# A change to a kernel

A Trainium2 kernel in raw Bass. Each change is traced through the code before it is run; then its result is given, and at the end why.

## The inputs

From the reference program:

~~~python
D_MODEL = 1024
BATCH = 1
SEQ = 1024
DEPTH = 1
DEC_BATCH = 1
DEC_SEQ = 512
PAST_LEN = 128
MIX_WIDTH = D_MODEL
POOL_WIDTH = MIX_WIDTH // 2
HG_WIDTH = MIX_WIDTH - POOL_WIDTH
POOL_WINDOWS = (2, 4, 8, 16)
POOL_GROUPS = len(POOL_WINDOWS)
POOL_GROUP_DIM = POOL_WIDTH // POOL_GROUPS
HG_EXPAND = 128
HG_HEADS = HG_WIDTH // HG_EXPAND
HG_DK = HG_EXPAND
HG_DV = HG_WIDTH // HG_HEADS
CHUNK = 16
IN_COLS = POOL_WIDTH + 5 * HG_WIDTH
N_GROUPS = 4
EXPERTS_PER_GROUP = 8
N_EXPERTS = N_GROUPS * EXPERTS_PER_GROUP
TOP_K = 2
D_EXPERT = D_MODEL // 2
EXPERT_BLOCK = 128
EPS = 1e-6
kernel_name = 'hybrid_pool_hgrn2_hiermoe_encoder'
_drawn_inputs = setup_inputs
def setup_inputs(seed: int = 0) -> dict:
    key = jax.random.key(seed)
    ks = jax.random.split(key, 20)
    def nrm(k, shape, scale):
        return jax.random.normal(k, shape, jnp.float32) * scale
    return {
        'x_prompt': nrm(ks[0], (BATCH, SEQ, D_MODEL), 1.0),
        'x_sample': nrm(ks[1], (DEC_BATCH, DEC_SEQ, D_MODEL), 1.0),
        'w_in': nrm(ks[2], (DEPTH, D_MODEL, IN_COLS), D_MODEL ** -0.5),
        'w_out': nrm(ks[3], (DEPTH, MIX_WIDTH, D_MODEL), MIX_WIDTH ** -0.5),
        'pool_w': nrm(ks[4], (DEPTH, POOL_GROUPS, POOL_GROUP_DIM, POOL_GROUP_DIM), POOL_GROUP_DIM ** -0.5),
        'pool_scale': 1.0 + nrm(ks[5], (DEPTH, POOL_WIDTH), 0.02),
        'hg_lb_fwd': nrm(ks[6], (DEPTH + 1, HG_WIDTH), 0.5),
        'hg_lb_bwd': nrm(ks[7], (DEPTH + 1, HG_WIDTH), 0.5),
        'hg_norm_gain': 1.0 + nrm(ks[8], (DEPTH, HG_DV), 0.02),
        'norm_mix': 1.0 + nrm(ks[9], (DEPTH, D_MODEL), 0.02),
        'norm_ffn': 1.0 + nrm(ks[10], (DEPTH, D_MODEL), 0.02),
        'router_group_w': nrm(ks[11], (DEPTH, D_MODEL, N_GROUPS), D_MODEL ** -0.5),
        'router_group_b': nrm(ks[12], (DEPTH, N_GROUPS), 0.01),
        'router_expert_w': nrm(ks[13], (DEPTH, D_MODEL, N_EXPERTS), D_MODEL ** -0.5),
        'router_expert_b': nrm(ks[14], (DEPTH, N_EXPERTS), 0.01),
        'expert_w1': nrm(ks[15], (DEPTH, N_EXPERTS, D_MODEL, D_EXPERT), D_MODEL ** -0.5),
        'expert_w3': nrm(ks[16], (DEPTH, N_EXPERTS, D_MODEL, D_EXPERT), D_MODEL ** -0.5),
        'expert_w2': nrm(ks[17], (DEPTH, N_EXPERTS, D_EXPERT, D_MODEL), D_EXPERT ** -0.5),
        'norm_final': 1.0 + nrm(ks[18], (D_MODEL,), 0.02),
    }
def setup_inputs(seed=0):
    import zlib
    import numpy as np
    out = dict(_drawn_inputs(seed))
    spreads = {}
    factors = {'pool_scale': 8.324,
     'hg_norm_gain': 11.744,
     'router_group_b': 15.991,
     'router_expert_b': 16.537,
     'norm_final': 8.404,
     'norm_ffn': 3.816}
    for name, (base, spread) in spreads.items():
        noise = np.random.default_rng([zlib.crc32(name.encode()), seed]).standard_normal(out[name].shape)
        drawn = base * np.exp(spread * noise) if base else spread * noise
        out[name] = jnp.asarray(drawn.astype(out[name].dtype))
    for name, factor in factors.items():
        out[name] = (out[name] * factor).astype(out[name].dtype)
    return out
~~~

## The kernel

This version passes the check below. Parts that the changes do not touch are left out, as marked.

~~~python
import concourse.bass as bass
from concourse import mybir
from contextlib import ExitStack
P = 128
D = 1024
KT = D // P
T_PROMPT, T_SAMPLE = 1024, 512
T = T_PROMPT + T_SAMPLE
NT = T // P
GT = 512
NG = T // GT
BG = GT // P
HEADS = 4
SUB = 32
NSUB = P // SUB
WIDTH = 512
Q, FF, FB, OG, VAL = range(5)
SECTION_COLUMN = [1 * WIDTH, 2 * WIDTH, 3 * WIDTH, 5 * WIDTH, 4 * WIDTH]
SECTIONS = len(SECTION_COLUMN)
UNITS = SECTIONS * NG
POOLS = 4
POOL_UNITS = POOLS * NG
WINDOWS = (2, 4, 8, 16)
PAD = 8
POOL_W = T + 4 * PAD
EPS = 1e-6
FWD, BWD = 0, 1
STEPS = [(BWD, 2), (BWD, 1), (BWD, 0), (FWD, 0), (FWD, 1), (FWD, 2)]
NEW_SEQUENCE = {(BWD, 2), (BWD, 1), (FWD, 0), (FWD, 2)}
NS = len(STEPS)
BEFORE, PER_STEP = 3, 2
assert BEFORE + NS * PER_STEP == UNITS
W_LOADS = [(), (0,), (), (1,), (2,), (3, 4)]
N_GROUPS, PER_GROUP = 4, 8
NE = N_GROUPS * PER_GROUP
NLOG = N_GROUPS + NE
FE = 512
FT = FE // P
MAX_BLOCKS = (2 * T + NE * (P - 1)) // P
MIN_BLOCKS = 2 * T // P
SLOTS = MAX_BLOCKS * P
C_MIX, C_SCALE, C_GAIN, C_LB = 0, KT, KT + POOLS, KT + POOLS + 1
C_N = C_LB + 4 * HEADS
R_FFN, R_FINAL, R_BIAS = 0, D, 2 * D
R_N = 2 * D + NLOG
def pool_column(t):
    return PAD + t + (2 * PAD if t >= T_PROMPT else 0)
def static(i, value):
    return isinstance(i, int) and i == value
def trunk_program(nc, x_all, w_in, w_out, pool_w, cols, rows, inv_count, router_w,
                  w1, w3, w2, out):
    f32, i32, u32 = mybir.dt.float32, mybir.dt.int32, mybir.dt.uint32
    ALU, ACT, AX = mybir.AluOpType, mybir.ActivationFunctionType, mybir.AxisListType
    ds = bass.ds
    def scratch(name, shape, dt=f32):
        return nc.dram_tensor(name, shape, dt, kind="Internal").ap()
    u_dram = scratch("u_dram", (HEADS * SECTIONS * P, T))
    mix_dram = scratch("mix_dram", (KT * P, T))
    x1_dram = scratch("x1_dram", (T, D))
    xn_dram = scratch("xn_dram", (T, D))
    y_dram = scratch("y_dram", (SLOTS, D))
    always, mixing = ExitStack(), ExitStack()
    def sb(stack, name, shape, dt=f32):
        return stack.enter_context(nc.sbuf_tensor(name, shape, dt))
    with always:
        def sem(name):
            return always.enter_context(nc.semaphore(name))
        bank = [always.enter_context(nc.psum_tensor(f"bank{i}", [P, 512], f32)) for i in range(8)]
# ... lines 69 to 71 left out
        eps_col = sb(always, "eps_col", [P, 1])
        ss = sb(always, "ss", [P, 2])
        rstd = sb(always, "rstd", [P, 2])
# ... lines 75 to 86 left out
        LW = NSUB * (P + SUB)
# ... lines 88 to 109 left out
        zeros = sb(mixing, "zeros", [P, D])
# ... lines 111 to 115 left out
        mixing.pop_all().close()
        experts, projecting, blockwise = ExitStack(), ExitStack(), ExitStack()
        rowc = sb(experts, "rowc", [P, R_N])
        w1t = sb(experts, "w1t", [P, 2, KT, FE])
        w3t = sb(experts, "w3t", [P, 2, KT, FE])
        w2t = sb(experts, "w2t", [P, 2, FT, D])
        logits = sb(experts, "logits", [P, NT, NLOG])
        gate = sb(experts, "gate", [P, NT, 2])
        slot_of = sb(experts, "slot_of", [P, 2, NT], i32)
        token_of = sb(experts, "token_of", [P, MAX_BLOCKS + 1], i32)
        expert_of = sb(experts, "expert_of", [P, MAX_BLOCKS + 1], i32)
        blocks_over = sb(experts, "blocks_over", [P, 1], i32)
        wout = sb(projecting, "wout", [P, KT, D])
        mixt = sb(projecting, "mixt", [P, 2, KT, P])
# ... lines 130 to 135 left out
        group_rank = sb(blockwise, "group_rank", [P, N_GROUPS])
        expert_rank = sb(blockwise, "expert_rank", [P, NE])
        token_id = sb(blockwise, "token_id", [P, NT])
        lane = sb(blockwise, "lane", [P, P])
        before = sb(blockwise, "before", [P, P])
        masked = sb(blockwise, "masked", [P, NT, NE])
        pick = [sb(blockwise, f"pick{j}", [P, NT, NE]) for j in range(2)]
# ... lines 143 to 146 left out
        offset = sb(blockwise, "offset", [P, NT + 1, NE])
        bcount = sb(blockwise, "bcount", [P, NE])
        bend = sb(blockwise, "bend", [P, NE])
        bcmp = sb(blockwise, "bcmp", [P, (MAX_BLOCKS + 1) * NE])
        bsum = sb(blockwise, "bsum", [P, MAX_BLOCKS + 1])
        where = sb(blockwise, "where", [P, 2, NT])
        whole = sb(blockwise, "whole", [P, 3, 2 * NT], i32)
        parts = sb(blockwise, "parts", [P, 2, 2 * NT])
        hot = sb(blockwise, "hot", [P, 2, P])
        hotb = sb(blockwise, "hotb", [P, 2, MAX_BLOCKS + 1])
        gidx = sb(blockwise, "gidx", [P, 2, 2], i32)
        xg = sb(blockwise, "xg", [P, 2, D])
        xgT = sb(blockwise, "xgT", [P, KT, P])
        sil = sb(blockwise, "sil", [P, FE])
        hid = sb(blockwise, "hid", [P, FE])
        hidT = sb(blockwise, "hidT", [P, FT, P])
        yst = sb(blockwise, "yst", [P, 2, D])
        ya = sb(blockwise, "ya", [P, 2, 2, D])
        blockwise.pop_all().close()
        experts.pop_all().close()
        consts_ready = sem("consts_ready")
        cols_loaded = sem("cols_loaded")
        x_loaded = [sem(f"x_loaded{s}") for s in range(2)]
        y_zeroed = sem("y_zeroed")
        rms_ready = sem("rms_ready")
        rstd_ready = sem("rstd_ready")
        xs_ready = sem("xs_ready")
# ... lines 174 to 227 left out
        hot_ready = sem("hot_ready")
        hot_used = sem("hot_used")
        routed = sem("routed")
        gidx_ready = sem("gidx_ready")
        pool_turn = sem("pool_turn")
        xg_loaded = [sem(f"xg_loaded{s}") for s in range(2)]
# ... lines 234 to 236 left out
        xgT_ready = sem("xgT_ready")
        xgT_copied = sem("xgT_copied")
# ... lines 239 to 243 left out
        hidT_copied = sem("hidT_copied")
        y_ready = sem("y_ready")
        y_copied = sem("y_copied")
        y_stored = [sem(f"y_stored{s}") for s in range(2)]
        cidx_ready = sem("cidx_ready")
        pair_loaded = [sem(f"pair_loaded{s}") for s in range(2)]
        xc_loaded = [sem(f"xc_loaded{s}") for s in range(2)]
        sum_ready = sem("sum_ready")
        rms3_ready = sem("rms3_ready")
        out_ready = sem("out_ready")
        out_stored = [sem(f"out_stored{s}") for s in range(2)]
        dve_step = sem("dve_step")
        act_step = sem("act_step")
        pool_step = sem("pool_step")
        PROJ = bank[0:3]
        TK, TV, KV, SC, OUT = bank[3:8]
        MS = TV
        CONSTS = 10
        def ge(eng, s, value):
            if not isinstance(value, int) or value > 0:
                eng.wait_ge(s, value)
        class Chain:
            def __init__(self, eng, s):
                self.eng, self.sem, self.base, self.n, self.off, self.per = eng, s, 0, 0, None, 0
            def value(self):
                return self.base + self.n if self.off is None else self.off * self.per + (self.base + self.n)
            def link(self, ins):
                ins.then_inc(self.sem, 1)
                self.n += 1
                self.eng.wait_ge(self.sem, self.value())
            def start(self):
                self.base, self.n = self.base + self.n, 0
            def enter(self, off, per):
                self.start()
                self.off, self.per = off, per
            def leave(self, iterations):
                assert self.n == self.per, (self.n, self.per)
                self.base, self.n, self.off = self.base + self.per * iterations, 0, None
# ... lines 282 to 293 left out
        def unit_number(h, u):
            return h * UNITS + (POOL_UNITS + u)
        def by_dve(u):
            return u // NG in (Q, OG)
# ... lines 298 to 303 left out
        def _(sp):
            def load_x(t, s):
                sp.dma_start(xin[:, s, :], x_all[ds(t * P, P), :]).then_inc(x_loaded[s], 16)
# ... lines 307 to 329 left out
            def recurrence_loads(h):
                for s in range(3):
                    sp.wait_ge(u_stored[s], h * (16 * SECTIONS) + 16 * SECTIONS)
                for n, (d, g) in enumerate(STEPS):
                    ge(sp, kT_ready, h * NS + (n - 1))
                    for j, sec in enumerate((Q, FF + d, VAL)[:3 if d == BWD else 2]):
                        sp.dma_start(rin[:, n % 2, j, :],
                                     u_dram[ds((h * SECTIONS + sec) * P, P), g * GT:(g + 1) * GT]
                                     ).then_inc(rin_loaded[n % 2], 16)
                    if d == BWD:
                        gg = NG - 1 - g
                        ge(sp, mix_ready, h * NG + (gg + 1 - NG))
                        sp.dma_start(ogate[:, gg, :],
                                     u_dram[ds((h * SECTIONS + OG) * P, P), gg * GT:(gg + 1) * GT]
                                     ).then_inc(ogate_loaded[gg], 16)
                    for sec in (() if isinstance(h, int) and h >= HEADS - 2 else W_LOADS[n]):
                        sp.wait_ge(gemm_done, unit_number(h + 1, (sec + 1) * NG))
                        load_w(h * P + (SECTION_COLUMN[sec] + 2 * P), sec)
            recurrence_loads(0)
            with sp.Fori(1, HEADS - 2) as h:
                recurrence_loads(h)
            recurrence_loads(HEADS - 2)
            recurrence_loads(HEADS - 1)
            sp.wait_ge(y_zeroed, 16)
            for g in range(NG):
                sp.wait_ge(mix_stored[g], 16 * (POOLS + HEADS))
            sp.dma_start(wout[:, :, :], w_out.rearrange("(k p) n -> p k n", p=P)).then_inc(wout_loaded, 16)
            sp.dma_start(rw[:, :, :], router_w.rearrange("(k p) n -> p k n", p=P)).then_inc(wout_loaded, 16)
            sp.dma_start(rowc[:, :], rows).then_inc(wout_loaded, 16)
            def load_tile(t, s):
                sp.dma_start(mixt[:, s, :, :],
                             mix_dram[:, ds(t * P, P)].rearrange("(k p) n -> p k n", p=P)).then_inc(mixt_loaded[s], 16)
                sp.dma_start(xres[:, s, :], x_all[ds(t * P, P), :]).then_inc(xres_loaded[s], 16)
            def store_tile(t, s):
# ... lines 364 to 376 left out
            def load_expert(b, s):
                e = sp.value_load(expert_of[0:1, ds(b, 1)], min_val=0, max_val=NE - 1)
                if not isinstance(b, int):
                    sp.wait_ge(h1_ready, b - 1)
                sp.dma_start(w1t[:, s, :, :], w1[ds(e * D, D), :].rearrange("(k p) n -> p k n", p=P)
                             ).then_inc(w1_loaded[s], 16)
                if not isinstance(b, int):
                    sp.wait_ge(h3_ready, b - 1)
                sp.dma_start(w3t[:, s, :, :], w3[ds(e * D, D), :].rearrange("(k p) n -> p k n", p=P)
                             ).then_inc(w3_loaded[s], 16)
                if not isinstance(b, int):
                    sp.wait_ge(y_ready, 2 * b - 2)
                sp.dma_start(w2t[:, s, :, :], w2[ds(e * FE, FE), :].rearrange("(k p) n -> p k n", p=P)
                             ).then_inc(w2_loaded[s], 16)
# ... lines 391 to 393 left out
                for s in range(2):
                    with sp.If(2 * i + s < used):
                        load_expert(2 * i + s, s)
            def load_x1(t, s):
                if not isinstance(t, int):
                    sp.wait_ge(out_stored[s], 8 * t - 8 * s)
                sp.dma_start(xg[:, s, :], x1_dram[ds(t * P, P), :]).then_inc(xc_loaded[s], 16)
            sp.wait_ge(y_copied, 2 * used)
            load_x1(0, 0)
            load_x1(1, 1)
            with sp.Fori(1, NT // 2) as i:
                for s in range(2):
                    load_x1(2 * i + s, s)
            for s in range(2):
                sp.wait_ge(x1_stored[s], 8 * NT)
                sp.wait_ge(out_stored[s], 8 * NT)
        @block.gpsimd
        def _(pool):
            n = [0]
# ... lines 413 to 475 left out
                      allow_small_or_imprecise_dtypes=True)
            pool.iota(expert_rank[:, :], pattern=[[-1, NE]], base=NE, channel_multiplier=0,
                      allow_small_or_imprecise_dtypes=True)
            pool.iota(token_id[:, :], pattern=[[P, NT]], base=0, channel_multiplier=1,
                      allow_small_or_imprecise_dtypes=True)
            pool.iota(lane[:, :], pattern=[[1, P]], base=0, channel_multiplier=0,
                      allow_small_or_imprecise_dtypes=True)
            pool.affine_select(out=before[:, :], in_=ones[:, :], compare_op=ALU.is_gt, fill=0.0,
                               base=0, pattern=[[1, P]], channel_multiplier=-1).then_inc(ranks_ready, 1)
            pool.wait_ge(routed, 1)
            used = pool.value_load(blocks_over[0:1, 0:1], min_val=0, max_val=MAX_BLOCKS - MIN_BLOCKS) + MIN_BLOCKS
            def gather_rows(b, s):
                pool.wait_ge(gidx_ready, b + 1)
                pool.sem_inc(pool_turn, 1)
                pool.indirect_dma_start(out=xg[:, s, :], out_offset=None, in_=xn_dram[:, :],
                                        in_offset=bass.IndirectOffsetOnAxis(ap=gidx[:, s, 0:1], axis=0)
                                        ).then_inc(xg_loaded[s], 16)
            gather_rows(0, 0)
            gather_rows(1, 1)
            with pool.Fori(1, (MAX_BLOCKS + 1) // 2) as i:
                for s in range(2):
                    with pool.If(2 * i + s < used + 1):
                        gather_rows(2 * i + s, s)
            for s in range(2):
                pool.wait_ge(y_stored[s], 16 * ((used + (1 - s)) >> 1))
            pool.sem_inc(pool_turn, 1)
            def gather_pair(t, s):
                pool.wait_ge(cidx_ready, t + 1)
                pool.sem_inc(pool_turn, 1)
                for j in range(2):
                    pool.indirect_dma_start(out=ya[:, s, j, :], out_offset=None, in_=y_dram[:, :],
                                            in_offset=bass.IndirectOffsetOnAxis(ap=gidx[:, s, j:j + 1], axis=0)
                                            ).then_inc(pair_loaded[s], 16)
            with pool.Fori(0, NT // 2) as i:
                for s in range(2):
                    gather_pair(2 * i + s, s)
            pool.wait_ge(y_zeroed, 16)
        @block.scalar
        def _(act):
            chain = Chain(act, act_step)
            act.wait_ge(cols_loaded, 16)
            act.wait_ge(consts_ready, CONSTS)
            def normalise(t, s, i):
                act.wait_ge(x_loaded[s], i * 16 + 16)
                ge(act, xT_ready, 2 * t - 2)
                chain.link(act.activation(xs[:, s, :], xin[:, s, :], ACT.Square, accum_out=ss[:, s:s + 1]))
                act.activation(ss[:, s:s + 1], ss[:, s:s + 1], ACT.Sqrt, bias=eps_col[:, 0:1],
                               scale=1.0 / D).then_inc(rms_ready, 1)
                act.wait_ge(rstd_ready, t + 1)
                act.activation(xs[:, s, :], xin[:, s, :], ACT.Copy, scale=rstd[:, s:s + 1]).then_inc(xs_ready, 1)
# ... lines 526 to 530 left out
                for s in range(2):
                    normalise(2 * i + s, s, i)
            chain.leave(NT // 2 - 1)
            act.dma_start(y_dram[MIN_BLOCKS * P:SLOTS, :].rearrange("(b p) d -> p b d", p=P),
                          zeros[:, :].unsqueeze(1).to_broadcast([P, MAX_BLOCKS - MIN_BLOCKS, D])
                          ).then_inc(y_zeroed, 16)
            act.wait_ge(lbw_ready, 1)
            act.activation(lbw[:, :, :, :], lbw[:, :, :, :], ACT.Exp).then_inc(lbexp_ready, 1)
            def pool_outputs(c):
                for g in range(NG):
                    act.wait_ge(py_ready, c * NG + g + 1)
                    ge(act, mix_stored[g], 16 * c)
                    act.activation(mixst[:, g, :], bank[3 + g][:, :], ACT.Copy,
                                   scale=colc[:, C_SCALE + c:C_SCALE + c + 1]).then_inc(pmix_ready, 1)
# ... lines 545 to 622 left out
            def square_sum(done, count, x, junk, signal):
                act.wait_ge(done, count)
                chain.link(act.activation(junk, x, ACT.Square, accum_out=ss[:, 0:1]))
                act.activation(ss[:, 1:2], ss[:, 0:1], ACT.Sqrt, bias=eps_col[:, 0:1],
                               scale=1.0 / D).then_inc(signal, 1)
# ... lines 628 to 655 left out
            def copy_xgT(b):
                for half in range(2):
                    act.wait_ge(xgT_ready, 2 * b + (half + 1))
                    act.activation(xgT[:, half * KT // 2:(half + 1) * KT // 2, :],
                                   bank[half][:, :].rearrange("p (k c) -> p k c", c=P),
                                   ACT.Copy).then_inc(xgT_copied, 1)
            def store_y(b, s):
                act.wait_ge(y_copied, 2 * b + 2)
                act.dma_start(y_dram[ds(b * P, P), :], yst[:, s, :]).then_inc(y_stored[s], 16)
            def expert_block(b, s):
                act.wait_ge(h1_ready, b + 1)
                ge(act, hid_ready, b)
                act.activation(sil[:, :], bank[2][:, :], ACT.Silu).then_inc(sil_ready, 1)
                copy_xgT(b + 1)
                if not static(b, 0):
                    store_y(b - 1, 1 - s)
            copy_xgT(0)
            expert_block(0, 0)
            with act.Fori(0, (MAX_BLOCKS - 1) // 2) as i:
                for s in (1, 0):
                    b = 2 * i + (2 - s)
                    with act.If(b < used):
                        expert_block(b, s)
            act.wait_ge(y_copied, 2 * used)
            for s in range(2):
                with act.If(((used + (1 - s)) & 1) < 1):
                    act.dma_start(y_dram[ds((used - 1) * P, P), :], yst[:, s, :]).then_inc(y_stored[s], 16)
            def finish(t, s):
                square_sum(sum_ready, t + 1, xg[:, s, :], ya[:, s, 0, :], rms3_ready)
                act.wait_ge(out_ready, t + 1)
                act.dma_start(out[ds(t * P, P), :], ya[:, s, 1, :]).then_inc(out_stored[s], 16)
            chain.start()
            with act.Fori(0, NT // 2) as i:
                chain.enter(i, 2)
                for s in range(2):
                    finish(2 * i + s, s)
            chain.leave(NT // 2)
        @block.vector
        def _(dve):
            chain = Chain(dve, dve_step)
# ... lines 696 to 754 left out
            def subs(x):
                return x[:, :].rearrange("p (s c) -> p s c", c=SUB)
# ... lines 757 to 912 left out
            BIG = 1.0e30
# ... lines 914 to 955 left out
            link(dve.memset(bcmp[:, 0:NE], 1.0))
            link(dve.tensor_tensor_scan(bend[:, :], bcmp[:, 0:NE], bcount[:, :], 0.0, ALU.mult, ALU.add))
            link(dve.tensor_scalar(blocks_over[:, :], bend[:, NE - 1:NE], -float(MIN_BLOCKS), None, ALU.add))
            nb = MAX_BLOCKS + 1
            bc3 = bcmp[:, :].rearrange("p (b e) -> p b e", e=NE)
            link(dve.tensor_tensor(bc3[:, :, :], bend[:, :].unsqueeze(1).to_broadcast([P, nb, NE]),
                                   lane[:, 0:nb].unsqueeze(2).to_broadcast([P, nb, NE]), ALU.is_le))
# ... lines 963 to 972 left out
                link(dve.tensor_tensor(masked[:, :, :], pick[j][:, :, :], slots[:, :, :], ALU.mult))
                link(dve.tensor_reduce(where[:, j, :], masked[:, :, :], axis=AX.X, op=ALU.add))
            flat = where[:, :, :].rearrange("p j t -> p (j t)")
            link(dve.tensor_copy(slot_of[:, :, :].rearrange("p j t -> p (j t)"), flat))
            link(dve.tensor_copy(whole[:, 0, :], flat))
            link(dve.tensor_single_scalar(whole[:, 1, :], whole[:, 0, :], 7, ALU.logical_shift_right))
            link(dve.tensor_single_scalar(whole[:, 2, :], whole[:, 0, :], P - 1, ALU.bitwise_and))
            link(dve.tensor_copy(parts[:, :, :], whole[:, 1:3, :]))
            for c in range(2 * NT):
                ge(dve, hot_used, c - 1)
                dve.tensor_scalar(hot[:, c % 2, :], lane[:, :], parts[:, 1, c:c + 1], None, ALU.is_equal)
                dve.tensor_scalar(hotb[:, c % 2, :], lane[:, 0:nb], parts[:, 0, c:c + 1],
                                  token_id[:, c % NT:c % NT + 1], ALU.is_equal, ALU.mult).then_inc(hot_ready, 1)
            dve.wait_ge(hot_used, 2 * NT)
            dve.tensor_copy(token_of[:, :], bank[2][:, 0:nb]).then_inc(routed, 1)
            dve.wait_ge(routed, 1)
            used = dve.value_load(blocks_over[0:1, 0:1], min_val=0, max_val=MAX_BLOCKS - MIN_BLOCKS) + MIN_BLOCKS
            def next_rows(b, s):
                if not isinstance(b, int):
                    dve.wait_ge(xg_loaded[s], b * 8 - 8 * s)
                    dve.wait_ge(xgT_ready, 2 * b - 2)
                dve.tensor_copy(gidx[:, s, 0:1], token_of[:, ds(b, 1)]).then_inc(gidx_ready, 1)
            def hidden(b):
                dve.wait_ge(sil_ready, b + 1)
                dve.wait_ge(h3_ready, b + 1)
                ge(dve, hidT_ready, b)
                dve.tensor_tensor(hid[:, :], sil[:, :], bank[3][:, :], ALU.mult).then_inc(hid_ready, 1)
            def copy_hidT(b):
                dve.wait_ge(hidT_ready, b + 1)
                dve.tensor_copy(hidT[:, :, :], bank[4][:, :].rearrange("p (k c) -> p k c", c=P)
                                ).then_inc(hidT_copied, 1)
            def copy_y(b, s):
                if not (isinstance(b, int) and b < 2):
                    dve.wait_ge(y_stored[s], b * 8 - 8 * s)
                for half in range(2):
                    dve.wait_ge(y_ready, 2 * b + (half + 1))
                    dve.tensor_copy(yst[:, s, half * 512:(half + 1) * 512],
                                    bank[5 + half][:, :]).then_inc(y_copied, 1)
            next_rows(0, 0)
            next_rows(1, 1)
            hidden(0)
            def expert_step(b, s):
                next_rows(b + 1, 1 - s)
                copy_hidT(b - 1)
                hidden(b)
                copy_y(b - 1, 1 - s)
            expert_step(1, 1)
            expert_step(2, 0)
            with dve.Fori(1, (MAX_BLOCKS - 1) // 2) as i:
                for s in (1, 0):
                    b = 2 * i + (2 - s)
                    with dve.If(b < used):
                        expert_step(b, s)
            dve.wait_ge(hidT_ready, used)
            dve.tensor_copy(hidT[:, :, :], bank[4][:, :].rearrange("p (k c) -> p k c", c=P)).then_inc(hidT_copied, 1)
            for s in range(2):
                with dve.If(((used + (1 - s)) & 1) < 1):
                    dve.wait_ge(y_stored[s], (used - 1) * 8 - 8 * s)
                    for half in range(2):
                        dve.wait_ge(y_ready, 2 * used - 1 + half)
                        dve.tensor_copy(yst[:, s, half * 512:(half + 1) * 512],
                                        bank[5 + half][:, :]).then_inc(y_copied, 1)
            def pair_rows(t, s):
                if not isinstance(t, int):
                    dve.wait_ge(pair_loaded[s], 16 * t - 16 * s)
                    dve.wait_ge(out_stored[s], 8 * t - 8 * s)
                dve.tensor_copy(gidx[:, s, :], slot_of[:, :, ds(t, 1)].rearrange("p j o -> p (j o)")
                                ).then_inc(cidx_ready, 1)
            def combine(t, s):
                dve.wait_ge(xc_loaded[s], 8 * t + (16 - 8 * s))
                dve.wait_ge(pair_loaded[s], 16 * t + (32 - 16 * s))
                acc = xg[:, s, :]
                g2 = gate[:, ds(t, 1), :].rearrange("p o j -> p (o j)")
                link(dve.scalar_tensor_tensor(out=acc, in0=ya[:, s, 0, :], scalar=g2[:, 0:1], in1=acc,
                                              op0=ALU.mult, op1=ALU.add))
                dve.scalar_tensor_tensor(out=acc, in0=ya[:, s, 1, :], scalar=g2[:, 1:2], in1=acc,
                                         op0=ALU.mult, op1=ALU.add).then_inc(sum_ready, 1)
                dve.wait_ge(rms3_ready, t + 1)
                link(dve.reciprocal(rstd[:, 0:1], ss[:, 1:2]))
                dve.scalar_tensor_tensor(out=ya[:, s, 1, :], in0=acc, scalar=rstd[:, 0:1],
                                         in1=rowc[:, R_FINAL:R_FINAL + D], op0=ALU.mult,
                                         op1=ALU.mult).then_inc(out_ready, 1)
            for s in range(2):
                dve.wait_ge(xg_loaded[s], 16 * ((used + (2 - s)) >> 1))
                pair_rows(s, s)
            chain.start()
            with dve.Fori(0, NT // 2 - 1) as i:
                chain.enter(i, 4)
                for s in range(2):
                    combine(2 * i + s, s)
                    pair_rows(2 * i + (s + 2), s)
            chain.leave(NT // 2 - 1)
            for s in range(2):
                combine(NT - 2 + s, s)
        @block.tensor
        def _(pe):
            pe.wait_ge(consts_ready, CONSTS)
# ... lines 1070 to 1233 left out
            chosen = work[:, :, :].rearrange("p t e -> p (t e)")
            pe.matmul(bank[0][:, 0:NT * NE], before[:, :], chosen, start=True, stop=True)
            pe.matmul(bank[1][:, 0:NT * NE], ones[:, :], chosen, start=True, stop=True).then_inc(count_ready, 1)
            nb = MAX_BLOCKS + 1
            for c in range(2 * NT):
                pe.wait_ge(hot_ready, c + 1)
                pe.matmul(bank[2][:, 0:nb], hot[:, c % 2, :], hotb[:, c % 2, :],
                          start=(c == 0), stop=(c == 2 * NT - 1)).then_inc(hot_used, 1)
            pe.wait_ge(routed, 1)
            used = pe.value_load(blocks_over[0:1, 0:1], min_val=0, max_val=MAX_BLOCKS - MIN_BLOCKS) + MIN_BLOCKS
            def transpose_rows(b, s):
                pe.wait_ge(xg_loaded[s], b * 8 + (16 - 8 * s))
                for half in range(2):
                    ge(pe, xgT_copied, 2 * b + (half - 1))
# ... lines 1248 to 1282 left out
            def expert_step(b, s):
                first_up(b, s)
                transpose_hidden(b - 1)
                second_up(b, s)
                transpose_rows(b + 1, 1 - s)
                down(b - 1, 1 - s)
# ... lines 1289 to 1299 left out
def kernel(**inputs):
# ... lines 1301 to 1325 left out
    args = [nc.dram_tensor(k, v.shape, f32, kind="ExternalInput").ap() for k, v in arrays.items()]
    out = nc.dram_tensor("y", (T, D), f32, kind="ExternalOutput").ap()
# ... lines 1328 to 1331 left out
~~~

## The check

Each version is built for the chip and then run in the instruction-level simulator with its race detector on. The run must end, and the outputs must be finite and agree with the reference within bounds. A version can fail by a data race, a semaphore race, a deadlock, NaN or inf, wrong values, a read of memory that it has not written, or a refusal by the build. The simulator fills memory that was never written with NaN and refuses most reads of bytes that still belong to an earlier tile. The race detector takes semaphore waits and drains, with what follows from them, as order. Queue order serves between TensorE's matmuls and transposes, except in the row-tile case below; on another engine it does not order a compute instruction's write after an earlier compute instruction's read, whatever the distance. It also counts as data races, when nothing orders them, two engines on one PSUM bank and 32-partition quadrant, reads included; two matmuls from different row tiles of one tiling mode into one bank and quadrant; and two Pool instructions in which different Q7 cores both read or both write the same 16 partitions, the cores being counted from each operand's start partition. A wait on an engine's compute instruction covers its earlier compute instructions. Most reads of SBUF or PSUM bytes last written under another tensor's name are refused, padding included.

## Change 1, to the kernel above

~~~diff
--- before.py
+++ after.py
@@ -38,7 +38,7 @@
 FT = FE // P
 MAX_BLOCKS = (2 * T + NE * (P - 1)) // P
 MIN_BLOCKS = 2 * T // P
-SLOTS = MAX_BLOCKS * P
+BLOCK_COLUMNS = MAX_BLOCKS + 2
 C_MIX, C_SCALE, C_GAIN, C_LB = 0, KT, KT + POOLS, KT + POOLS + 1
 C_N = C_LB + 4 * HEADS
 R_FFN, R_FINAL, R_BIAS = 0, D, 2 * D
@@ -56,9 +56,8 @@
         return nc.dram_tensor(name, shape, dt, kind="Internal").ap()
     u_dram = scratch("u_dram", (HEADS * SECTIONS * P, T))
     mix_dram = scratch("mix_dram", (KT * P, T))
-    x1_dram = scratch("x1_dram", (T, D))
-    xn_dram = scratch("xn_dram", (T, D))
-    y_dram = scratch("y_dram", (SLOTS, D))
+    x1_dram = scratch("x1_dram", (T + P, D))
+    xn_dram = scratch("xn_dram", (T + P, D))
     always, mixing = ExitStack(), ExitStack()
     def sb(stack, name, shape, dt=f32):
         return stack.enter_context(nc.sbuf_tensor(name, shape, dt))
@@ -116,14 +115,16 @@
         mixing.pop_all().close()
         experts, projecting, blockwise = ExitStack(), ExitStack(), ExitStack()
         rowc = sb(experts, "rowc", [P, R_N])
-        w1t = sb(experts, "w1t", [P, 2, KT, FE])
-        w3t = sb(experts, "w3t", [P, 2, KT, FE])
+        wup = sb(experts, "wup", [P, 2, 2, KT, FE])
+        w1t, w3t = wup[:, :, 0, :, :], wup[:, :, 1, :, :]
+        final = wup[:, :, :, :, :].rearrange("p s w k n -> p (s w k n)")[:, 0:NT * D].rearrange(
+            "p (t d) -> p t d", d=D)
         w2t = sb(experts, "w2t", [P, 2, FT, D])
         logits = sb(experts, "logits", [P, NT, NLOG])
         gate = sb(experts, "gate", [P, NT, 2])
-        slot_of = sb(experts, "slot_of", [P, 2, NT], i32)
-        token_of = sb(experts, "token_of", [P, MAX_BLOCKS + 1], i32)
-        expert_of = sb(experts, "expert_of", [P, MAX_BLOCKS + 1], i32)
+        token_of = sb(experts, "token_of", [P, BLOCK_COLUMNS], i32)
+        gate_of = sb(experts, "gate_of", [P, BLOCK_COLUMNS])
+        expert_of = sb(experts, "expert_of", [P, BLOCK_COLUMNS], i32)
         blocks_over = sb(experts, "blocks_over", [P, 1], i32)
         wout = sb(projecting, "wout", [P, KT, D])
         mixt = sb(projecting, "mixt", [P, 2, KT, P])
@@ -136,6 +137,7 @@
         group_rank = sb(blockwise, "group_rank", [P, N_GROUPS])
         expert_rank = sb(blockwise, "expert_rank", [P, NE])
         token_id = sb(blockwise, "token_id", [P, NT])
+        row_id = sb(blockwise, "row_id", [P, 1])
         lane = sb(blockwise, "lane", [P, P])
         before = sb(blockwise, "before", [P, P])
         masked = sb(blockwise, "masked", [P, NT, NE])
@@ -147,27 +149,30 @@
         offset = sb(blockwise, "offset", [P, NT + 1, NE])
         bcount = sb(blockwise, "bcount", [P, NE])
         bend = sb(blockwise, "bend", [P, NE])
-        bcmp = sb(blockwise, "bcmp", [P, (MAX_BLOCKS + 1) * NE])
-        bsum = sb(blockwise, "bsum", [P, MAX_BLOCKS + 1])
+        bcmp = sb(blockwise, "bcmp", [P, BLOCK_COLUMNS * NE])
+        bsum = sb(blockwise, "bsum", [P, BLOCK_COLUMNS])
         where = sb(blockwise, "where", [P, 2, NT])
         whole = sb(blockwise, "whole", [P, 3, 2 * NT], i32)
         parts = sb(blockwise, "parts", [P, 2, 2 * NT])
         hot = sb(blockwise, "hot", [P, 2, P])
-        hotb = sb(blockwise, "hotb", [P, 2, MAX_BLOCKS + 1])
-        gidx = sb(blockwise, "gidx", [P, 2, 2], i32)
+        hotb = sb(blockwise, "hotb", [P, 2, 2, BLOCK_COLUMNS])
+        slot_free = sb(blockwise, "slot_free", [P, BLOCK_COLUMNS])
+        gidx = sb(blockwise, "gidx", [P, 2], i32)
+        sidx = sb(blockwise, "sidx", [P, 2], i32)
         xg = sb(blockwise, "xg", [P, 2, D])
         xgT = sb(blockwise, "xgT", [P, KT, P])
         sil = sb(blockwise, "sil", [P, FE])
         hid = sb(blockwise, "hid", [P, FE])
         hidT = sb(blockwise, "hidT", [P, FT, P])
         yst = sb(blockwise, "yst", [P, 2, D])
-        ya = sb(blockwise, "ya", [P, 2, 2, D])
+        junk = sb(blockwise, "junk", [P, D])
+        fss = sb(blockwise, "fss", [P, 3, NT])
         blockwise.pop_all().close()
         experts.pop_all().close()
         consts_ready = sem("consts_ready")
         cols_loaded = sem("cols_loaded")
         x_loaded = [sem(f"x_loaded{s}") for s in range(2)]
-        y_zeroed = sem("y_zeroed")
+        tails_zeroed = sem("tails_zeroed")
         rms_ready = sem("rms_ready")
         rstd_ready = sem("rstd_ready")
         xs_ready = sem("xs_ready")
@@ -244,14 +249,12 @@
         hidT_copied = sem("hidT_copied")
         y_ready = sem("y_ready")
         y_copied = sem("y_copied")
-        y_stored = [sem(f"y_stored{s}") for s in range(2)]
-        cidx_ready = sem("cidx_ready")
-        pair_loaded = [sem(f"pair_loaded{s}") for s in range(2)]
-        xc_loaded = [sem(f"xc_loaded{s}") for s in range(2)]
-        sum_ready = sem("sum_ready")
+        y_added = [sem(f"y_added{s}") for s in range(2)]
+        final_loaded = sem("final_loaded")
         rms3_ready = sem("rms3_ready")
+        gain_ready = sem("gain_ready")
         out_ready = sem("out_ready")
-        out_stored = [sem(f"out_stored{s}") for s in range(2)]
+        out_stored = sem("out_stored")
         dve_step = sem("dve_step")
         act_step = sem("act_step")
         pool_step = sem("pool_step")
@@ -350,7 +353,7 @@
                 recurrence_loads(h)
             recurrence_loads(HEADS - 2)
             recurrence_loads(HEADS - 1)
-            sp.wait_ge(y_zeroed, 16)
+            sp.wait_ge(tails_zeroed, 32)
             for g in range(NG):
                 sp.wait_ge(mix_stored[g], 16 * (POOLS + HEADS))
             sp.dma_start(wout[:, :, :], w_out.rearrange("(k p) n -> p k n", p=P)).then_inc(wout_loaded, 16)
@@ -394,19 +397,18 @@
                 for s in range(2):
                     with sp.If(2 * i + s < used):
                         load_expert(2 * i + s, s)
-            def load_x1(t, s):
-                if not isinstance(t, int):
-                    sp.wait_ge(out_stored[s], 8 * t - 8 * s)
-                sp.dma_start(xg[:, s, :], x1_dram[ds(t * P, P), :]).then_inc(xc_loaded[s], 16)
-            sp.wait_ge(y_copied, 2 * used)
-            load_x1(0, 0)
-            load_x1(1, 1)
-            with sp.Fori(1, NT // 2) as i:
-                for s in range(2):
-                    load_x1(2 * i + s, s)
+            for s in range(2):
+                sp.wait_ge(y_added[s], 16 * ((used + (1 - s)) >> 1))
+            with sp.Fori(0, NT // 2) as i:
+                sp.dma_start(final[:, ds(2 * i, 2), :], x1_dram[ds(2 * i * P, 2 * P), :].rearrange(
+                    "(t p) d -> p t d", p=P)).then_inc(final_loaded, 16)
+            with sp.Fori(0, NT) as t:
+                sp.wait_ge(out_ready, 2 * t + 2)
+                sp.dma_start(out[ds(t * P, P), :], final[:, ds(t, 1), :].rearrange("p o d -> p (o d)")
+                             ).then_inc(out_stored, 16)
             for s in range(2):
                 sp.wait_ge(x1_stored[s], 8 * NT)
-                sp.wait_ge(out_stored[s], 8 * NT)
+            sp.wait_ge(out_stored, 16 * NT)
         @block.gpsimd
         def _(pool):
             n = [0]
@@ -476,9 +478,11 @@
                       allow_small_or_imprecise_dtypes=True)
             pool.iota(expert_rank[:, :], pattern=[[-1, NE]], base=NE, channel_multiplier=0,
                       allow_small_or_imprecise_dtypes=True)
-            pool.iota(token_id[:, :], pattern=[[P, NT]], base=0, channel_multiplier=1,
+            pool.iota(token_id[:, :], pattern=[[P, NT]], base=-T, channel_multiplier=1,
                       allow_small_or_imprecise_dtypes=True)
             pool.iota(lane[:, :], pattern=[[1, P]], base=0, channel_multiplier=0,
+                      allow_small_or_imprecise_dtypes=True)
+            pool.iota(row_id[:, :], pattern=[[0, 1]], base=0, channel_multiplier=1,
                       allow_small_or_imprecise_dtypes=True)
             pool.affine_select(out=before[:, :], in_=ones[:, :], compare_op=ALU.is_gt, fill=0.0,
                                base=0, pattern=[[1, P]], channel_multiplier=-1).then_inc(ranks_ready, 1)
@@ -488,28 +492,34 @@
                 pool.wait_ge(gidx_ready, b + 1)
                 pool.sem_inc(pool_turn, 1)
                 pool.indirect_dma_start(out=xg[:, s, :], out_offset=None, in_=xn_dram[:, :],
-                                        in_offset=bass.IndirectOffsetOnAxis(ap=gidx[:, s, 0:1], axis=0)
+                                        in_offset=bass.IndirectOffsetOnAxis(ap=gidx[:, s:s + 1], axis=0)
                                         ).then_inc(xg_loaded[s], 16)
-            gather_rows(0, 0)
-            gather_rows(1, 1)
-            with pool.Fori(1, (MAX_BLOCKS + 1) // 2) as i:
-                for s in range(2):
-                    with pool.If(2 * i + s < used + 1):
-                        gather_rows(2 * i + s, s)
+            def add_outputs(b, s):
+                pool.wait_ge(y_copied, 2 * b + 2)
+                if not static(b, 0):
+                    pool.wait_ge(y_added[1 - s], 8 * b + (8 * s))
+                pool.sem_inc(pool_turn, 1)
+                pool.indirect_dma_start(out=x1_dram[:, :],
+                                        out_offset=bass.IndirectOffsetOnAxis(ap=sidx[:, s:s + 1], axis=0),
+                                        in_=yst[:, s, :], in_offset=None, compute_op=ALU.add
+                                        ).then_inc(y_added[s], 16)
+            for b in range(3):
+                gather_rows(b, b % 2)
+            gather_rows(3, 1)
+            add_outputs(0, 0)
+            gather_rows(4, 0)
+            add_outputs(1, 1)
+            with pool.Fori(1, (MAX_BLOCKS - 1) // 2) as i:
+                for s in (1, 0):
+                    b = 2 * i + (2 - s)
+                    with pool.If(b < used):
+                        gather_rows(b + 2, s)
+                        add_outputs(b - 1, 1 - s)
             for s in range(2):
-                pool.wait_ge(y_stored[s], 16 * ((used + (1 - s)) >> 1))
-            pool.sem_inc(pool_turn, 1)
-            def gather_pair(t, s):
-                pool.wait_ge(cidx_ready, t + 1)
-                pool.sem_inc(pool_turn, 1)
-                for j in range(2):
-                    pool.indirect_dma_start(out=ya[:, s, j, :], out_offset=None, in_=y_dram[:, :],
-                                            in_offset=bass.IndirectOffsetOnAxis(ap=gidx[:, s, j:j + 1], axis=0)
-                                            ).then_inc(pair_loaded[s], 16)
-            with pool.Fori(0, NT // 2) as i:
-                for s in range(2):
-                    gather_pair(2 * i + s, s)
-            pool.wait_ge(y_zeroed, 16)
+                with pool.If(((used + (1 - s)) & 1) < 1):
+                    add_outputs(used - 1, s)
+            for s in range(2):
+                pool.wait_ge(xg_loaded[s], 16 * ((used + (3 - s)) >> 1))
         @block.scalar
         def _(act):
             chain = Chain(act, act_step)
@@ -531,9 +541,8 @@
                 for s in range(2):
                     normalise(2 * i + s, s, i)
             chain.leave(NT // 2 - 1)
-            act.dma_start(y_dram[MIN_BLOCKS * P:SLOTS, :].rearrange("(b p) d -> p b d", p=P),
-                          zeros[:, :].unsqueeze(1).to_broadcast([P, MAX_BLOCKS - MIN_BLOCKS, D])
-                          ).then_inc(y_zeroed, 16)
+            for x in (x1_dram, xn_dram):
+                act.dma_start(x[T:T + P, :], zeros[:, :]).then_inc(tails_zeroed, 16)
             act.wait_ge(lbw_ready, 1)
             act.activation(lbw[:, :, :, :], lbw[:, :, :, :], ACT.Exp).then_inc(lbexp_ready, 1)
             def pool_outputs(c):
@@ -659,16 +668,11 @@
                     act.activation(xgT[:, half * KT // 2:(half + 1) * KT // 2, :],
                                    bank[half][:, :].rearrange("p (k c) -> p k c", c=P),
                                    ACT.Copy).then_inc(xgT_copied, 1)
-            def store_y(b, s):
-                act.wait_ge(y_copied, 2 * b + 2)
-                act.dma_start(y_dram[ds(b * P, P), :], yst[:, s, :]).then_inc(y_stored[s], 16)
             def expert_block(b, s):
                 act.wait_ge(h1_ready, b + 1)
                 ge(act, hid_ready, b)
                 act.activation(sil[:, :], bank[2][:, :], ACT.Silu).then_inc(sil_ready, 1)
                 copy_xgT(b + 1)
-                if not static(b, 0):
-                    store_y(b - 1, 1 - s)
             copy_xgT(0)
             expert_block(0, 0)
             with act.Fori(0, (MAX_BLOCKS - 1) // 2) as i:
@@ -676,20 +680,16 @@
                     b = 2 * i + (2 - s)
                     with act.If(b < used):
                         expert_block(b, s)
+            chain.start()
             act.wait_ge(y_copied, 2 * used)
-            for s in range(2):
-                with act.If(((used + (1 - s)) & 1) < 1):
-                    act.dma_start(y_dram[ds((used - 1) * P, P), :], yst[:, s, :]).then_inc(y_stored[s], 16)
-            def finish(t, s):
-                square_sum(sum_ready, t + 1, xg[:, s, :], ya[:, s, 0, :], rms3_ready)
-                act.wait_ge(out_ready, t + 1)
-                act.dma_start(out[ds(t * P, P), :], ya[:, s, 1, :]).then_inc(out_stored[s], 16)
-            chain.start()
-            with act.Fori(0, NT // 2) as i:
-                chain.enter(i, 2)
-                for s in range(2):
-                    finish(2 * i + s, s)
-            chain.leave(NT // 2)
+            with act.Fori(0, NT) as t:
+                chain.enter(t, 1)
+                act.wait_ge(final_loaded, ((t >> 1) * 16) + 16)
+                chain.link(act.activation(junk[:, :], final[:, ds(t, 1), :].rearrange("p o d -> p (o d)"), ACT.Square,
+                                          accum_out=fss[:, 0, ds(t, 1)]))
+                act.activation(fss[:, 1, ds(t, 1)], fss[:, 0, ds(t, 1)], ACT.Sqrt, bias=eps_col[:, 0:1],
+                               scale=1.0 / D).then_inc(rms3_ready, 1)
+            chain.leave(NT)
         @block.vector
         def _(dve):
             chain = Chain(dve, dve_step)
@@ -956,7 +956,7 @@
             link(dve.memset(bcmp[:, 0:NE], 1.0))
             link(dve.tensor_tensor_scan(bend[:, :], bcmp[:, 0:NE], bcount[:, :], 0.0, ALU.mult, ALU.add))
             link(dve.tensor_scalar(blocks_over[:, :], bend[:, NE - 1:NE], -float(MIN_BLOCKS), None, ALU.add))
-            nb = MAX_BLOCKS + 1
+            nb = BLOCK_COLUMNS
             bc3 = bcmp[:, :].rearrange("p (b e) -> p b e", e=NE)
             link(dve.tensor_tensor(bc3[:, :, :], bend[:, :].unsqueeze(1).to_broadcast([P, nb, NE]),
                                    lane[:, 0:nb].unsqueeze(2).to_broadcast([P, nb, NE]), ALU.is_le))
@@ -973,25 +973,31 @@
                 link(dve.tensor_tensor(masked[:, :, :], pick[j][:, :, :], slots[:, :, :], ALU.mult))
                 link(dve.tensor_reduce(where[:, j, :], masked[:, :, :], axis=AX.X, op=ALU.add))
             flat = where[:, :, :].rearrange("p j t -> p (j t)")
-            link(dve.tensor_copy(slot_of[:, :, :].rearrange("p j t -> p (j t)"), flat))
             link(dve.tensor_copy(whole[:, 0, :], flat))
             link(dve.tensor_single_scalar(whole[:, 1, :], whole[:, 0, :], 7, ALU.logical_shift_right))
             link(dve.tensor_single_scalar(whole[:, 2, :], whole[:, 0, :], P - 1, ALU.bitwise_and))
             link(dve.tensor_copy(parts[:, :, :], whole[:, 1:3, :]))
             for c in range(2 * NT):
                 ge(dve, hot_used, c - 1)
+                j, t = divmod(c, NT)
                 dve.tensor_scalar(hot[:, c % 2, :], lane[:, :], parts[:, 1, c:c + 1], None, ALU.is_equal)
-                dve.tensor_scalar(hotb[:, c % 2, :], lane[:, 0:nb], parts[:, 0, c:c + 1],
-                                  token_id[:, c % NT:c % NT + 1], ALU.is_equal, ALU.mult).then_inc(hot_ready, 1)
+                dve.tensor_scalar(hotb[:, c % 2, 0, :], lane[:, 0:nb], parts[:, 0, c:c + 1],
+                                  token_id[:, t:t + 1], ALU.is_equal, ALU.mult)
+                dve.tensor_scalar(hotb[:, c % 2, 1, :], lane[:, 0:nb], parts[:, 0, c:c + 1],
+                                  gate[:, t, j:j + 1], ALU.is_equal, ALU.mult).then_inc(hot_ready, 1)
             dve.wait_ge(hot_used, 2 * NT)
-            dve.tensor_copy(token_of[:, :], bank[2][:, 0:nb]).then_inc(routed, 1)
+            link(dve.tensor_scalar(slot_free[:, :], bank[2][:, 0:nb], 0.0, row_id[:, 0:1], ALU.is_equal, ALU.mult))
+            link(dve.scalar_tensor_tensor(out=slot_free[:, :], in0=bank[2][:, 0:nb], scalar=float(T),
+                                          in1=slot_free[:, :], op0=ALU.add, op1=ALU.add))
+            dve.tensor_copy(gate_of[:, :], bank[2][:, nb:2 * nb])
+            dve.tensor_copy(token_of[:, :], slot_free[:, :]).then_inc(routed, 1)
             dve.wait_ge(routed, 1)
             used = dve.value_load(blocks_over[0:1, 0:1], min_val=0, max_val=MAX_BLOCKS - MIN_BLOCKS) + MIN_BLOCKS
             def next_rows(b, s):
-                if not isinstance(b, int):
+                if not (isinstance(b, int) and b < 2):
                     dve.wait_ge(xg_loaded[s], b * 8 - 8 * s)
                     dve.wait_ge(xgT_ready, 2 * b - 2)
-                dve.tensor_copy(gidx[:, s, 0:1], token_of[:, ds(b, 1)]).then_inc(gidx_ready, 1)
+                dve.tensor_copy(gidx[:, s:s + 1], token_of[:, ds(b, 1)]).then_inc(gidx_ready, 1)
             def hidden(b):
                 dve.wait_ge(sil_ready, b + 1)
                 dve.wait_ge(h3_ready, b + 1)
@@ -1003,16 +1009,18 @@
                                 ).then_inc(hidT_copied, 1)
             def copy_y(b, s):
                 if not (isinstance(b, int) and b < 2):
-                    dve.wait_ge(y_stored[s], b * 8 - 8 * s)
+                    dve.wait_ge(y_added[s], b * 8 - 8 * s)
+                dve.tensor_copy(sidx[:, s:s + 1], token_of[:, ds(b, 1)])
                 for half in range(2):
                     dve.wait_ge(y_ready, 2 * b + (half + 1))
-                    dve.tensor_copy(yst[:, s, half * 512:(half + 1) * 512],
-                                    bank[5 + half][:, :]).then_inc(y_copied, 1)
+                    dve.tensor_scalar(yst[:, s, half * 512:(half + 1) * 512], bank[5 + half][:, :],
+                                      gate_of[:, ds(b, 1)], None, ALU.mult).then_inc(y_copied, 1)
             next_rows(0, 0)
             next_rows(1, 1)
+            next_rows(2, 0)
             hidden(0)
             def expert_step(b, s):
-                next_rows(b + 1, 1 - s)
+                next_rows(b + 2, s)
                 copy_hidT(b - 1)
                 hidden(b)
                 copy_y(b - 1, 1 - s)
@@ -1027,43 +1035,21 @@
             dve.tensor_copy(hidT[:, :, :], bank[4][:, :].rearrange("p (k c) -> p k c", c=P)).then_inc(hidT_copied, 1)
             for s in range(2):
                 with dve.If(((used + (1 - s)) & 1) < 1):
-                    dve.wait_ge(y_stored[s], (used - 1) * 8 - 8 * s)
-                    for half in range(2):
-                        dve.wait_ge(y_ready, 2 * used - 1 + half)
-                        dve.tensor_copy(yst[:, s, half * 512:(half + 1) * 512],
-                                        bank[5 + half][:, :]).then_inc(y_copied, 1)
-            def pair_rows(t, s):
-                if not isinstance(t, int):
-                    dve.wait_ge(pair_loaded[s], 16 * t - 16 * s)
-                    dve.wait_ge(out_stored[s], 8 * t - 8 * s)
-                dve.tensor_copy(gidx[:, s, :], slot_of[:, :, ds(t, 1)].rearrange("p j o -> p (j o)")
-                                ).then_inc(cidx_ready, 1)
-            def combine(t, s):
-                dve.wait_ge(xc_loaded[s], 8 * t + (16 - 8 * s))
-                dve.wait_ge(pair_loaded[s], 16 * t + (32 - 16 * s))
-                acc = xg[:, s, :]
-                g2 = gate[:, ds(t, 1), :].rearrange("p o j -> p (o j)")
-                link(dve.scalar_tensor_tensor(out=acc, in0=ya[:, s, 0, :], scalar=g2[:, 0:1], in1=acc,
-                                              op0=ALU.mult, op1=ALU.add))
-                dve.scalar_tensor_tensor(out=acc, in0=ya[:, s, 1, :], scalar=g2[:, 1:2], in1=acc,
-                                         op0=ALU.mult, op1=ALU.add).then_inc(sum_ready, 1)
+                    copy_y(used - 1, s)
+            for half in range(2):
+                dve.tensor_copy(bank[half][:, :], rowc[:, R_FINAL + half * 512:R_FINAL + (half + 1) * 512]
+                                ).then_inc(gain_ready, 1)
+            dve.wait_ge(gain_ready, 2)
+            chain.start()
+            with dve.Fori(0, NT) as t:
+                chain.enter(t, 1)
                 dve.wait_ge(rms3_ready, t + 1)
-                link(dve.reciprocal(rstd[:, 0:1], ss[:, 1:2]))
-                dve.scalar_tensor_tensor(out=ya[:, s, 1, :], in0=acc, scalar=rstd[:, 0:1],
-                                         in1=rowc[:, R_FINAL:R_FINAL + D], op0=ALU.mult,
-                                         op1=ALU.mult).then_inc(out_ready, 1)
-            for s in range(2):
-                dve.wait_ge(xg_loaded[s], 16 * ((used + (2 - s)) >> 1))
-                pair_rows(s, s)
-            chain.start()
-            with dve.Fori(0, NT // 2 - 1) as i:
-                chain.enter(i, 4)
-                for s in range(2):
-                    combine(2 * i + s, s)
-                    pair_rows(2 * i + (s + 2), s)
-            chain.leave(NT // 2 - 1)
-            for s in range(2):
-                combine(NT - 2 + s, s)
+                link(dve.reciprocal(fss[:, 2, ds(t, 1)], fss[:, 1, ds(t, 1)]))
+                for half in range(2):
+                    x = final[:, ds(t, 1), half * 512:(half + 1) * 512].rearrange("p o d -> p (o d)")
+                    dve.scalar_tensor_tensor(out=x, in0=x, scalar=fss[:, 2, ds(t, 1)], in1=bank[half][:, :],
+                                             op0=ALU.mult, op1=ALU.mult).then_inc(out_ready, 1)
+            chain.leave(NT)
         @block.tensor
         def _(pe):
             pe.wait_ge(consts_ready, CONSTS)
@@ -1234,10 +1220,10 @@
             chosen = work[:, :, :].rearrange("p t e -> p (t e)")
             pe.matmul(bank[0][:, 0:NT * NE], before[:, :], chosen, start=True, stop=True)
             pe.matmul(bank[1][:, 0:NT * NE], ones[:, :], chosen, start=True, stop=True).then_inc(count_ready, 1)
-            nb = MAX_BLOCKS + 1
+            nb = BLOCK_COLUMNS
             for c in range(2 * NT):
                 pe.wait_ge(hot_ready, c + 1)
-                pe.matmul(bank[2][:, 0:nb], hot[:, c % 2, :], hotb[:, c % 2, :],
+                pe.matmul(bank[2][:, 0:2 * nb], hot[:, c % 2, :], hotb[:, c % 2, :, :].rearrange("p j b -> p (j b)"),
                           start=(c == 0), stop=(c == 2 * NT - 1)).then_inc(hot_used, 1)
             pe.wait_ge(routed, 1)
             used = pe.value_load(blocks_over[0:1, 0:1], min_val=0, max_val=MAX_BLOCKS - MIN_BLOCKS) + MIN_BLOCKS
~~~

### Trace

1. Hunks in diff order.
- Constants: SLOTS becomes BLOCK_COLUMNS. T = 1536, NT = 12, MAX_BLOCKS = 7136 // 128 = 55, MIN_BLOCKS = 24, BLOCK_COLUMNS = 57.
- DRAM: y_dram goes; x1_dram and xn_dram gain 128 rows.
- SBUF: wup holds w1t and w3t and is viewed as `final`; slot_of and ya go; gate_of, row_id, slot_free, sidx, junk, fss arrive.
- Semaphores: tails_zeroed, y_added[2], final_loaded, gain_ready and a single out_stored.
- SP: waits for tails, loads `final`, stores `out`.
- Pool: token_id base -T, row_id, gathers two blocks ahead, accumulating scatter.
- ACT: zeroes the tails; store_y goes; sum-of-squares loop over `final`.
- DVE: two-plane hotb, slot_free, gated copy_y, gain copied into banks 0 and 1, closing scale loop.
- PE: 114-column routing matmul into bank 2.

2. Space and views. ya frees 16 KiB; junk adds 4 KiB, and hotb, bcmp, gate_of and fss add under 1 KiB, so blockwise shrinks. wup has 2·2·8·512 = 16384 elements and `final` needs 12·1024 = 12288, under the same tensor name. The limit is not approached.

3. Does routing still give exact indices? token_id is 128t + p - 1536, from -1536 to -1, so a used slot is never 0. `slot_free` is first (x == 0)·row, then x + 1536 + slot_free: the token for a used slot, 1536 + p for an empty one. The tail rows 1536..1663 exist in both DRAM tensors. The matmul width 2·57 = 114 fits one bank, and each DVE instruction has one PSUM tensor input. `dve.tensor_copy(token_of...).then_inc(routed, 1)` follows the gate_of copy, and `dve.wait_ge(routed, 1)` covers both. Closed.

4. Tails. ACT's two DMAs give tails_zeroed 32 and SP waits for 32 before loading wout, whose load leads to routed. Thus the zero rows precede gathers and adds. Empty slots gather zeros and have gate 0, so they add 0. x1 stores precede the adds only through store_tile and setup lines that are left out; the former x1 load also relied on such an order.

5. Gather indices. DVE runs next_rows 0, 1, 2, then b+2 in each step: 3, 4, 5 and so on. At b = 54 the column is 56, inside 57. For next_rows(2,0) the waits are xg_loaded[0] ≥ 16 and xgT_ready ≥ 2, which block 0 supplies. For b = 20, slot 0, they are 160 and 38: ten even gathers and the transposes through block 18. Pool gathers 0, 1, 2, 3, then add 0, gather 4, add 1, then gather b+2 with add b-1.
Can copy_y block a gather? copy_y(2,0) needs y_added[0] ≥ 16, from add 0, issued before gather 4. gather 5 needs the index from next_rows(5), which precedes copy_y(2) on DVE. No cycle in the printed lines. Pool's last waits, for used = 24, are 16·13 on both slots, which matches 26 gathers.

6. Accumulation. The Trainium skill's DMA page warns that duplicate destinations in one accumulating DMA lose additions, and that overlapping accumulates lose writes. One block belongs to one expert and empty rows differ by p, so names are unique for two distinct choices; first_max is left out. add 1 waits y_added[0] ≥ 16, add 2 waits y_added[1] ≥ 16, add 3 waits y_added[0] ≥ 32: every add waits for its predecessor. For used = 24 the last add is 23, slot 1, waiting y_added[0] ≥ 192 = 12 adds. sidx[s] is rewritten only after copy_y's y_added wait, and y_copied covers its write. Closed.

7. Reuse of wup as `final`. SP waits for all y_added; the last add waits y_copied 2·used, which follows the last down matmuls, after all up matmuls in PE program order. The weight readers are finished. Closed.

8. Does something still use banks 0 and 1 when DVE writes the gain? The write is
`dve.tensor_copy(bank[half][:, :], rowc[...])`
right after copy_y(used - 1). The other users are transpose_rows on PE and copy_xgT on ACT. For used = 24, PE's step 23 transposes block 24, and ACT's `expert_block(23, 1)` runs `sil`, then `copy_xgT(24)`, reading bank[0] and bank[1] and raising xgT_copied to 49 and 50.
PE's write of block 24 precedes down(23), so y_ready covers it. ACT's reads are a different matter. DVE's latest ACT-derived wait is `dve.wait_ge(sil_ready, b + 1)` at b = 23, and sil_ready is raised before copy_xgT(24). A wait on an earlier ACT instruction does not cover later ones.

9. Does PE carry that order indirectly? transpose_rows(24) waits xgT_copied ≥ 2·24 - 1 = 47 and 48, which are the copies of block 23. Counts 49 and 50 would be needed by first_up(24) or transpose_rows(25), and neither runs for used = 24. The data path of down(23) uses hidT, copied by DVE, and w2t. Bodies of down and transpose_hidden, and PE's tail, are left out, but nothing printed there gives a reason to wait on block 24's copy.
Other DVE waits: copy_y(23) needs y_added for block 21; next_rows(25) needs xgT_ready for block 23. `rms3_ready`, which does follow copy_xgT(24) on ACT, is awaited only after both gain copies. `gain_ready` orders DVE with itself. So ACT's read and DVE's write of banks 0 and 1 are unordered by the printed lines. The former code never touched these banks from DVE at that point. The Trainium skill's PSUM page makes two engines on one bank and quadrant an error needing a semaphore.

10. The closing loops. SP issues six `final` loads, all adding 16 to final_loaded, with no wait between. ACT waits 16 for t = 0 and 1, 48 for t = 4, 96 for t = 10. With six DMAs in flight on one count, 16 need not belong to load 0: the DMA page warns of exactly this and says completion is not FIFO per issuing engine. That is a second fault, of the semaphore kind.
The rest holds: DVE waits rms3_ready t + 1, links the reciprocal, scales two halves, out_ready reaches 2t + 2 (24 at t = 11), and SP stores; out_stored is awaited at 192.

11. Ranking. The gain copies run right after the last copy_y, before the last add completes and before any `final` load is issued, so the bank 0 and 1 conflict is met before the final_loaded wait. Its one reservation is the unprinted PE tail; if that tail waited on the last copies, the semaphore fault would come first. The forecast is a data race on PSUM banks 0 and 1 between ACT's copy_xgT(used) and DVE's gain copy.

Verdict before the run: it fails with a data race (chance of passing: 6 in 100).

### Result

The version failed with a data race.

~~~text
PsumBankConflict: PSUM bank conflict (core 0): DVE WRITE(bank0) and the earlier Activation READ(bank0) both use PSUM bank 0, partitions 0-31, and nothing orders them: the earlier instruction is Activation instruction #444 and engine DVE is only synchronized with Activation instructions through #443.
Prior Instruction I-1761 : ACT Activation wait:S[xgT_ready]>=R[Activation_tmp_1758] out=[dt.float32@xgT_set:[[1024, 128], [1, 512]]] in=[dt.float32@bank0_set:[[512, 128], [1, 512]], 0, 1, 0] func=ActivationFunctionType.Copy  update:S[xgT_copied]++1
Current Instruction I-3676 : DVE TensorCopy out=[dt.float32@bank0_set:[[512, 128], [1, 512]]] in=[dt.float32@rowc_set+1024:[[2084, 128], [1, 512]]]  update:S[gain_ready]++1
~~~

## Trying a fix

Steps 8 and 9 found this: Activation #444 is the bank 0 half of `copy_xgT(used)`, DVE's gain copy knows only #443. The copies total 2 * used + 2 on `xgT_copied`, which DVE must await. Step 10's `final_loaded` slip is mended too: ACT awaits all six loads.

~~~diff
--- before.py
+++ after.py
@@ -685,5 +685,5 @@
             with act.Fori(0, NT) as t:
                 chain.enter(t, 1)
-                act.wait_ge(final_loaded, ((t >> 1) * 16) + 16)
+                act.wait_ge(final_loaded, 8 * NT)
                 chain.link(act.activation(junk[:, :], final[:, ds(t, 1), :].rearrange("p o d -> p (o d)"), ACT.Square,
                                           accum_out=fss[:, 0, ds(t, 1)]))
@@ -1037,4 +1037,5 @@
                 with dve.If(((used + (1 - s)) & 1) < 1):
                     copy_y(used - 1, s)
+            dve.wait_ge(xgT_copied, 2 * used + 2)
             for half in range(2):
                 dve.tensor_copy(bank[half][:, :], rowc[:, R_FINAL + half * 512:R_FINAL + (half + 1) * 512]
~~~

`copy_xgT(0)` and one copy per block give exactly 2 * used + 2 counts, none depending on the gain copies, so the new wait ends and orders both banks. The wait for 8 * NT = 96 counts every increment of the six loads, so none is left to race. The closing loops have not yet been reached by a run; their counts agree on paper, and a fault hidden there is the main risk. Chance of passing: 85 in 100.

The patched version passed the check.

The run confirms that the patched version passes the check; it was not run on a chip. The wait on `xgT_copied` cures the bank fault with little more order than needed: the bank 0 write needs a count of 2 * used + 1 only, and also waits for the bank 1 copy. The wait for 8 * NT is coarser: ACT's first squares can no longer overlap the later `final` loads. No run shows that the hunk was needed.

## Why change 1 failed

The deciding rule is the check's: two engines on one PSUM bank and quadrant need an order, reads included. Before the change, DVE read the gain from `rowc` and did not write banks 0 and 1 at this point.

A chip is exposed too: the Trainium skill's PSUM page says such accesses overlapping in time raise `PSUM_COLLISION` and may return wrong data. Whether they would overlap there was not run.

The trace in hindsight. Steps 8 and 9 decide the case and hold. Step 9 rested on PE's left-out tail, and the result settles that it gave DVE no saving order. Step 11's "before the last add completes and before any `final` load is issued" is a timing guess that no wait enforces. Steps 4 and 6 leaned on left-out setup and `first_max`. The failing run did not report step 10's fault. By the printed lines it is real: a later load's increment of `final_loaded` is ordered neither after ACT's first wait nor after the increments which that wait counts. The patched version does not have it, since its wait counts all six loads.

To carry over. When a change gives an engine a new access to a PSUM bank and quadrant, a read or a write, find the accesses that the other engines make there, including a one-ahead copy of a block that nobody consumes. Check that each is ordered with the new one, directly or through a chain of waits. After an earlier access, an increment of that instruction or of a later compute instruction on its engine serves; one raised just before it does not.
